# A change to a kernel

A Trainium2 kernel in raw Bass. Each change is traced through the code before it is run; then its result is given, and at the end why.

## The inputs

From the reference program:

~~~python
D_MODEL = 1024
BATCH = 1
SEQ = 512
DEPTH = 1
HEAD_DIM = 64
D_MIX = D_MODEL
A_HEADS = D_MIX // 2 // HEAD_DIM
A_KV = A_HEADS // 4
B_HEADS = D_MIX // 2 // HEAD_DIM
B_KV = B_HEADS // 4
D_A = A_HEADS * HEAD_DIM
D_B = B_HEADS * HEAD_DIM
KV_A = A_KV * HEAD_DIM
KV_B = B_KV * HEAD_DIM
N_HEADS_TOTAL = A_HEADS + B_HEADS
SWA_WINDOW = 128
ATTN_BLOCK = 128
CMP_LEN = 32
CMP_STRIDE = 16
CMP_HIDDEN = 256
SEL_LEN = 64
SEL_TOPK = 16
NSA_WINDOW = 512
NSA_Q_CHUNK = 32
N_NSA_BRANCHES = 3
N_BUCKETS = 32
MAX_DISTANCE = 128
FORCE_BONUS = 1e4
EPS = 1e-6
PROJ_SIZES = (D_A, KV_A, KV_A, D_A,
              D_B, KV_B, KV_B, KV_B, KV_B, KV_B, KV_B, D_B, B_HEADS * N_NSA_BRANCHES)
D_PROJ = sum(PROJ_SIZES)
DEPTH_2 = 2
GRID_W = 64
CTX_LEN = 256
N_MIXERS = 4
NORM_EPS = 1e-6
ROPE_THETA = 10000.0
BLOCK = 128
NEG_INF = -1e30
DIFF_HEADS = D_MODEL // (2 * HEAD_DIM)
DIFF_V_DIM = 2 * HEAD_DIM
DIFF_QK_WIDTH = 2 * DIFF_HEADS * HEAD_DIM
DIFF_V_WIDTH = DIFF_HEADS * DIFF_V_DIM
def setup_inputs(seed=0):
    out = dict(first_inputs(seed))
    for name, value in second_inputs(seed + 1).items():
        if name != "x":
            out[name + "_2"] = value
    return out
def setup_inputs(seed=0):
    import zlib
    import numpy as np
    out = dict(_drawn_inputs(seed))
    spreads = {}
    factors = {'b_ada': 8.0,
     'norm_gain': 5.069,
     'b_nsa_gate': 8.0,
     'q_gain_a': 8.0,
     'k_gain_a': 8.0,
     'sinks': 30.008,
     'q_gain_b': 8.0,
     'k_gain_cmp': 8.0,
     'k_gain_sel': 8.0,
     'k_gain_win': 8.0,
     'cmp_pos_k': 8.0,
     'w_cmp_k1': 4.762,
     'w_cmp_k2': 4.931,
     'rel_bias': 3.548,
     'diff_q_norm_2': 8.0,
     'diff_k_norm_2': 8.0,
     'diff_lam_q1_2': 64.0,
     'diff_lam_k1_2': 64.0,
     'diff_lam_q2_2': 8.0,
     'diff_lam_k2_2': 8.0,
     'diff_subln_2': 30.443,
     'norm2_2': 8.0}
    for name, (base, spread) in spreads.items():
        noise = np.random.default_rng([zlib.crc32(name.encode()), seed]).standard_normal(out[name].shape)
        drawn = base * np.exp(spread * noise) if base else spread * noise
        out[name] = jnp.asarray(drawn.astype(out[name].dtype))
    for name, factor in factors.items():
        out[name] = (out[name] * factor).astype(out[name].dtype)
    return out
~~~

## The kernel

This version passes the check below. Parts that the changes do not touch are left out, as marked.

~~~python
from contextlib import ExitStack
import numpy as np
import concourse.bass as bass
from concourse import mybir
F32 = mybir.dt.float32
F32R = mybir.dt.float32r
ALU = mybir.AluOpType
ACT = mybir.ActivationFunctionType
AX = mybir.AxisListType
P = 128
D = 1024
S = 512
CTX = 256
KEYS = S + CTX
KT = D // P
QT = S // P
HD = 64
# ... lines 18 to 29 left out
V_BADA, V_C, V_C2, V_CC, V_NG, V_N1, V_N2, V_CONV = 0, 24, 32, 40, 48, 56, 72, 88
V_QA, V_KA, V_QB, V_KCMP, V_KSEL, V_KWIN, V_DQ, V_DK, V_SUB, V_LAM = 112, 113, 114, 115, 116, 117, 118, 119, 120, 121
V_ADAB, V_POSK, V_POSV = 128, 224, 240
C_ID, C_BLK, C_ONE, C_ROT, C_MASK, C_HOT, C_HEAD, C_COS, C_SIN = 0, 128, 256, 384, 512, 768, 1408, 1424, 1680
C_KEEP = 768
C_ALL = 1936
STAGES = [
# ... lines 37 to 43 left out
    ("gate", 1, 1, 1, 0, 0),
# ... lines 45 to 49 left out
    ("wo1", 1, 4, 0, 0, 0),
    ("wo2", 1, 4, 0, 0, 0),
    ("ada5", 1, 0, 0, 2, 0),
    ("norm_d", 1, 0, 0, 1, 0),
# ... lines 54 to 66 stand in the diff
]
AFTER_NORM = ("kcvc", "up0", "conv_in", "up1")
def starts():
    g = t = u = n = 0
    out = {}
    for name, it, pg, pt, pu, pn in STAGES:
        out[name] = (g, t, u, n, pg, pt, pu, pn)
        g, t, u, n = g + it * pg, t + it * pt, u + it * pu, n + it * pn
    out["end"] = (g, t, u, n, 0, 0, 0, 0)
    return out
START = starts()
P_Z, P_DIFF, P_UP = START["z"][0], START["diff"][0], START["up0"][0]
SIDE_SLOT = 4
AHEAD = [START[name][0] for name in ("up0", "conv_in", "up1")]
def slot(p):
    for base in AHEAD:
        if base <= p < base + 2:
# ... lines 84 to 105 left out
SUM_BANKS = (3, 4)
# ... lines 107 to 115 left out
KINDS = ("KVQ", "KQV", "KQV", "KQV")
TILES = [(g, k, a) for g in range(GROUPS) for k, a in (NEXT_TILES if g else FIRST_TILES)]
# ... lines 118 to 148 left out
def splits_at(t):
# ... lines 150 to 152 left out
    for b in range(2, 3 * GROUPS):
        first = min(n for n in range(len(TILES)) if block_of(n) == b - 1) if b > 2 else 2
# ... lines 155 to 182 left out
A_SLOTS = 3
# ... lines 184 to 188 left out
class At:
    def __init__(self, stage, i=0):
        self.g0, self.t0, self.u0, self.n0, self.pg, self.pt, self.pu, self.pn = START[stage]
        self.i, self.stage = i, stage
    def first(self):
        return self.stage in AFTER_NORM and self.i == 0
    def panel(self, j):
        return self.g0 + j + self.pg * self.i
    def tile_round(self, t):
        return (self.t0 + t) // 2 + (self.pt // 2) * self.i
    def small(self, u):
        return self.u0 + u + self.pu * self.i
    def norm(self, n):
        return self.n0 + n + self.pn * self.i
def wait(eng, sem, value):
    if isinstance(value, int) and value <= 0:
        return
    eng.wait_ge(sem, value)
def hybrid_then_diff_conv(nc, ins, consts, dist_rows, dist_table, out):
    with ExitStack() as ctx:
        def sb(name, shape, dt=F32, stack=ctx):
            return stack.enter_context(nc.sbuf_tensor(name, shape, dt))
        def sem(name):
            return ctx.enter_context(nc.semaphore(name))
        H = sb("H", [P, KT, S])
        PAD_A = sb("PAD_A", [P, 24])
        WS = sb("WS", [P, 2, 8, P])
# ... lines 216 to 218 left out
        CN = sb("CN", [P, C_KEEP])
        VT = sb("VT", [P, 256])
        AW = sb("AW", [P, A_SLOTS, 1024])
        AA = sb("AA", [P, 2, 1024])
        SQ = sb("SQ", [P, 2, S])
        RAW = sb("RAW", [P, 2, S])
        LT = sb("LT", [P, S])
        RS = sb("RS", [P, 2, S])
# ... lines 227 to 230 left out
        M2 = sb("M2", [P, 12 * 8])
        MC = sb("MC", [P, 2 * 8])
        NS = sb("NS", [P, 8])
        EPSC = sb("EPSC", [P, 1])
        SM = sb("SM", [P, 64])
# ... lines 236 to 238 left out
        GD = sb("GD", [P, 2, HD])
        DS = sb("DS", [P, 116])
        IDENT, BLK, ONES, ROT = (CN[:, c:c + P] for c in (C_ID, C_BLK, C_ONE, C_ROT))
        one = ExitStack()
        with ExitStack() as start_up:
            AB = sb("AB", [P, KT, 2 * D], F32, start_up)
            XS = sb("XS", [P, QT, D], F32, start_up)
            VEC = sb("VEC", [P, 2, P], F32, start_up)
# ... lines 247 to 289 left out
        QD = sb("QD", [P, 2, 2, S], F32, two)
        KD = sb("KD", [P, 2, 2, KEYS], F32, two)
# ... lines 292 to 308 left out
        A3H = sb("A3H", [P, KT, S], F32R, three)
        A3L = sb("A3L", [P, KT, S], F32R, three)
        GH = sb("GH", [P, FT, S], F32R, three)
# ... lines 312 to 326 stand in the diff
        five.close()
        G_QA, G_QB, G_DQ, G_SUB, G_LAM = range(5)
        PS = ctx.enter_context(nc.psum_tensor("PS", [P, 8, S], F32))
# ... lines 330 to 339 left out
        w_hi, w_lo, w_used = sem("w_hi"), sem("w_lo"), sem("w_used")
        tile_done = sem("tile_done")
        acc_free = [sem(f"acc_free{b}") for b in range(2)]
# ... lines 343 to 354 left out
        ln_rs, ln_scale, ln_t, ln_hi, ln_lo = (sem(n) for n in ("ln_rs", "ln_scale", "ln_t", "ln_hi", "ln_lo"))
# ... lines 356 to 374 left out
            "d_half", "d_qk", "d_max", "d_exp", "d_rec", "d_coef", "d_out", "d_pt", "d_pto", "d_pv"))
        o_square, o_small, o_ln, o_root, o_scale, o_taken = (sem(n) for n in (
            "o_square", "o_small", "o_ln", "o_root", "o_scale", "o_taken"))
# ... lines 378 to 383 stand in the diff
        def passes(eng, stage):
            n = [it for name, it, *_ in STAGES if name == stage][0]
            for i in range(n):
                yield At(stage, i), not (stage == last_weights and i == n - 1)
# ... lines 388 to 393 left out
        def weights(p):
            s = slot(p)
            if s == SIDE_SLOT:
                return MH.rearrange("p k (h c) -> p (k h) c", h=2), ML.rearrange("p k (h c) -> p (k h) c", h=2)
            if s >= 9:
                return NH[:, s - 9, :, :], NL[:, s - 9, :, :]
            if s >= 7:
                return QH[:, s - 7, :, :], QL[:, s - 7, :, :]
            return (WH[:, s, :, :], WL[:, s, :, :]) if s < 2 else (XH[:, s - 2, :, :], XL[:, s - 2, :, :])
# ... lines 403 to 426 left out
        def loads_of(p):
            n = 0
            for q in range(p % 2, p + 1, 2):
                four = P_DIFF <= q < P_DIFF + 24 and KINDS[(q - P_DIFF) // 6][(q - P_DIFF) // 2 % 3] != "V"
# ... lines 431 to 438 left out
        def acc(a, t):
            return (a.t0 + t) % 2
        def bank_of(a, t):
            if a.first() and a.stage != "kcvc" and t < 2:
                return 2 + t
            return (a.t0 + t) % 2
# ... lines 445 to 472 left out
        def rows_in(eng, share):
            for v, src in small_rows()[share::2]:
                k, r = v // P, v % P
                if len(src.shape) == 3:
                    dst = VEC[r:r + 1, k, :].rearrange("r (h d) -> r h d", h=2)
                else:
                    dst = VEC[r:r + src.shape[0], k, 0:src.shape[1]]
                eng.dma_start(dst, src).then_inc(vec_in, 16)
        @block.sync
        def _(sp):
# ... lines 483 to 491 left out
            def panel(a, j, src, kts=8, cols=P):
                s = a.panel(j) % 2
                wait(sp, w_lo, 2 * (a.panel(j) - 1))
                sp.dma_start(WS[:, s, 0:kts, 0:cols], src).then_inc(w_loaded[s], 16)
# ... lines 496 to 538 left out
            for half in range(2):
                for c in range(4):
                    p = At("att").panel(8 + c) if half == 0 else At("w_out2").panel(c)
                    wait(sp, w_lo, 2 * (p - 1))
                    stage = WS[:, p % 2, :, :].rearrange("p a b -> p (a b)").rearrange("p (k c) -> p k c", k=4)
# ... lines 544 to 547 left out
            def staged(p, *parts):
                wait(sp, w_lo, 2 * (p - 1))
                stage = WS[:, p % 2, :, :].rearrange("p a b -> p (a b)").rearrange("p (k c) -> p k c", k=4)
                for c, n, src in parts:
                    sp.dma_start(stage[:, :, c:c + n], src).then_inc(w_loaded[p % 2], 16)
            for g in range(GROUPS):
                for kind, name in enumerate(KINDS[g]):
                    base = {"K": D, "V": 2 * D, "Q": 0}[name]
# ... lines 556 to 567 left out
            def ffn(l):
                w = ins["ffn_w_gate_up_2"][l]
                for a, _ in passes(sp, f"up{l}"):
                    panel(a, 0, columns(w, a.i * P))
                    panel(a, 1, columns(w, a.i * P + FF))
                w = ins["ffn_w_down_2"][l]
                for a, _ in passes(sp, f"down{l}"):
                    for j in range(2):
                        for k, kts in enumerate((8, 8, 6)):
                            panel(a, 3 * j + k, columns(w[k * D:k * D + kts * P, :], a.i * (2 * P) + j * P), kts)
# ... lines 578 to 619 left out
        def _(pe):
            mm, tp = pe.matmul, pe.transpose
            def take_panel(a, j):
                pe.wait_ge(w_lo, 2 * (a.panel(j) + 1))
                return slot(a.panel(j))
# ... lines 625 to 644 left out
            def linear(a, j, t, hi, lo, ready=None, base=0):
                b = take_acc(a, t)
                wh, wl = weights(a.panel(j))
                for k in range(KT):
                    if k % 4 == 0:
                        pe.wait_ge(w_lo, 2 * a.panel(j) + 1 + k // 4)
                    if ready is not None:
                        pe.wait_ge(ready, base + k + 1)
                    mm(PS[:, b, :], wl[:, k, :], hi[:, k, 0:S], start=(k == 0), stop=False)
                    mm(PS[:, b, :], wh[:, k, :], lo[:, k, 0:S], start=False, stop=False)
                    m = mm(PS[:, b, :], wh[:, k, :], hi[:, k, 0:S], start=False, stop=(k == KT - 1))
                m.then_inc(w_used, 1)
            def linear_pair(a, hi, lo, base):
                for t in range(2):
                    take_panel(a, t)
                tiles = [(weights(a.panel(t)), take_acc(a, t)) for t in range(2)]
                for k in range(KT):
                    pe.wait_ge(ln_lo, base + k + 1)
                    for (wh, wl), b in tiles:
                        mm(PS[:, b, :], wl[:, k, :], hi[:, k, 0:S], start=(k == 0), stop=False)
                        mm(PS[:, b, :], wh[:, k, :], lo[:, k, 0:S], start=False, stop=False)
# ... lines 666 to 671 stand in the diff
                    m = tp(PS[:, b, tt * P:(tt + 1) * P], src[:, tt, t * P:(t + 1) * P], IDENT)
                m.then_inc(tile_done, 1)
            def add_up(a, u, sums):
                bank = take_small(a, u)
                for f in range(KT):
                    m = mm(bank[:, f:f + 1], sums[:, f * P:(f + 1) * P], ONES[:, 0:1], start=True, stop=True)
# ... lines 678 to 685 left out
            def add_beside(a, u, n, bank):
                pe.wait_ge(part_sum, sums_before(n + 1))
                for f in range(KT):
                    m = mm(PS[:, bank, f:f + 1], AA[:, n % 2, f * P:(f + 1) * P], ONES[:, 0:1], start=True, stop=True)
                m.then_inc(small_done, 1)
            def square_sum(stage, count, beside=0):
                a = At(stage)
                pe.wait_ge(ss_add, count - 1)
                wait(pe, small_free, a.small(0) - beside)
                mm(PS[:, SMALL, :], ONES, SS[:, :], start=True, stop=True).then_inc(small_done, 1)
# ... lines 696 to 787 left out
            pe.wait_ge(acc_free[acc(At("gate"), 0)], At("gate").tile_round(0) + 1)
# ... lines 789 to 927 left out
            def mix_rows(bank, p, t, ks):
                wh, wl = weights(p)
# ... lines 930 to 988 left out
            def fill(n):
# ... lines 990 to 1004 left out
                for half in range(2):
# ... lines 1006 to 1008 left out
                    for k in range(KT):
                        wh, wl = weights(p + k // 4)
                        wh, wl = slab(wh, k % 4), slab(wl, k % 4)
# ... lines 1012 to 1078 left out
            def out_tile(t, half, ks, bank):
                p = At("wo1").g0 + 4 * half + t // 2
                pe.wait_ge(w_lo, 2 * (p + 1))
                wh, wl = weights(p)
# ... lines 1083 to 1140 left out
            for x in range(2):
                pe.wait_ge(wo_res, 8 + WO2_BANK.index(SUM_BANKS[x]) + 1)
                add_beside(At("ada5"), x, 4 + x, SUM_BANKS[x])
            def turn_out(f):
                a = At("down1", f // 2)
                pe.wait_ge(acc_free[acc(a, f % 2)], a.tile_round(f % 2) + 1)
                if f >= 4:
                    pe.wait_ge(out_kept, f - 3)
                for t in range(QT):
# ... lines 1150 to 1161 stand in the diff
                for a, _ in passes(pe, f"down{l}"):
                    for t in range(2):
                        b = take_acc(a, t)
                        for k, kts in enumerate((8, 8, 6)):
                            p = a.panel(3 * t + k)
                            for h in range(2):
                                pe.wait_ge(w_lo, 2 * p + 1 + h)
                                m = product(PS[:, b, :], slot(p), tiles_of(GH), tiles_of(GL), range(4 * h, min(kts, 4 * h + 4)),
                                            8 * k, k == 0 and h == 0, k == 2 and h == 1,
                                            FT * l if a.i == 0 and t == 0 else None)
                            m.then_inc(w_used, 1)
                            if l == 1 and a.i == 3 and t == 1 and k == 0:
                                turn_out(6)
                        if l == 1 and a.i and t == 0:
# ... lines 1176 to 1193 stand in the diff
        def _(act):
            f = act.activation
            def split(a, j, more=True):
                if not more:
                    return
                split_panel(a.panel(j))
            def split_panel(p):
                act.wait_ge(w_loaded[p % 2], loads_of(p))
                if previous(p) is None and P_DIFF <= p < P_UP:
                    act.wait_ge(y_lo, 8)
                elif previous(p) is not None:
                    act.wait_ge(w_used, used_by(previous(p)))
                if p - AHEAD[0] in (0, 1):
                    act.wait_ge(d_pv, UNITS_D)
                if p - AHEAD[1] in (0, 1):
                    act.wait_ge(w_used, At("down0", 3).panel(3) + 1)
                for half in range(2):
                    k = slice(4 * half, 4 * half + 4)
                    f(weights(p)[0][:, k, :], WS[:, p % 2, k, :], ACT.Copy).then_inc(w_hi, 1)
            def panel_done(a, j):
                act.wait_ge(w_used, a.panel(j) + 1)
            def squares(a, t, count, src):
                act.wait_ge(acc_free[acc(a, t)], a.tile_round(t) + 1)
# ... lines 1217 to 1235 left out
            def layer_norm(stage, L, dst, tok, bias, n=S, first_panels=None, tiles=range(KT)):
                if 0 in tiles:
                    root(At(stage), 0, RS[:, 0, 0:n], 1.0 / D, ln_rs, n)
                if first_panels is not None:
                    for j in range(2):
                        split(first_panels, j)
                for k in tiles:
                    act.wait_ge(ln_t, 8 * L + k + 1)
                    f(dst[:, k, tok], RAW[:, k % 2, 0:n], ACT.Identity, bias=bias[:, k:k + 1]).then_inc(ln_hi, 1)
# ... lines 1245 to 1248 left out
            for which, name in enumerate(("diff_q_norm_2", "diff_k_norm_2")):
                for half in range(2):
                    src, dst = ins[name][0], GD[:, which, 32 * half:32 * half + 32]
# ... lines 1252 to 1360 left out
            def exponent(v):
# ... lines 1362 to 1365 left out
                f(ZP[:, v % 4, 0:n], ZP[:, v % 4, 0:n], ACT.Exp, bias=SM[:, 4 + v % 4:5 + v % 4],
                  scale=-1.0, accum_out=SM[:, 8 + v % 16:9 + v % 16]).then_inc(p_exp, 1)
# ... lines 1368 to 1418 left out
            for v in range(N_ATT):
# ... lines 1420 to 1448 left out
                if v == 47:
                    act.wait_ge(ctx_sq, 2)
                    f(DS[:, 2:4], DS[:, 0:2], ACT.Ln, bias=EPSC[:, 0:1], scale=1.0 / D).then_inc(ctx_ln, 1)
                    act.wait_ge(ctx_ln, 1)
                    f(DS[:, 4:6], DS[:, 2:4], ACT.Exp, scale=-0.5).then_inc(ctx_rs, 1)
# ... lines 1454 to 1459 left out
            def residual_square(t):
                act.wait_ge(out_res, t + 1)
                wait(act, ss_add, 6 + t)
                f(SQ[:, t % 2, :], H[:, t, :], ACT.Square).then_inc(h_sq, 1)
            def residual_tile(a, t, per, r, more=True, squared=True):
# ... lines 1465 to 1475 stand in the diff
            split(a, 2)
            residual_square(2)
            residual_square(3)
            split(a, 3)
            split_panel(P_DIFF)
            residual_square(4)
            residual_square(5)
            split_panel(P_DIFF + 1)
            residual_square(6)
            residual_square(7)
            for q in range(2, 4):
                split_panel(P_DIFF + q)
            def norm_half(h):
                for k in range(KT):
                    act.wait_ge(ln_t, 8 + 8 * h + k + 1)
                    f(A2H[:, k, CTX * h:CTX * (h + 1)], RAW[:, k % 2, 0:CTX], ACT.Identity, bias=M2[:, k:k + 1]).then_inc(ln_hi, 1)
# ... lines 1492 to 1514 left out
            def take_turned(what):
# ... lines 1516 to 1523 left out
                dst = (KD if kind == "K" else QD)[:, g % 2, :, 2 * P * a:2 * P * (a + 1)]
                f(dst, PS[:, 1, :].rearrange("p (h t) -> p h t", h=2), ACT.Copy).then_inc(x_free, 1)
            def exponents(u):
# ... lines 1527 to 1529 left out
                for m in range(2):
                    den = DS_DEN1 + u % 2 if m else DS_DEN + u % 8
                    f(E[:, m, :], FLAT[:, 2 * S + m * KEYS:2 * S + (m + 1) * KEYS], ACT.Exp,
                      bias=small(DS_MAX + 2 * (u % 2) + m), accum_out=small(den)).then_inc(d_exp, 1)
# ... lines 1534 to 1559 left out
            for t in range(2, STEPS):
# ... lines 1561 to 1574 left out
                for q in splits_at(t) if not late else []:
                    split_panel(P_DIFF + q)
# ... lines 1577 to 1589 left out
                    split_head(hd)
            for t in range(8):
                act.wait_ge(wo_res, 8 + t + 1)
# ... lines 1593 to 1631 stand in the diff
            def split(a, j, more=True):
                if not more:
                    return
                split_panel(a.panel(j))
            def split_panel(p):
                hi, lo = weights(p)
# ... lines 1638 to 1644 stand in the diff
                dve.wait_ge(h_sq, count + 1)
                wait(dve, ss_add, count - 1)
                tt(SS[:, :], SS[:, :], SQ[:, t % 2, :], ALU.add).then_inc(ss_add, 1)
            def clear_squares(k):
                dve.memset(SS[:, :], 0.0).then_inc(ss_zero, 1)
                dve.wait_ge(ss_zero, k - 1)
            def add_pieces(first, end):
                for i in range(first, end):
                    n, k = divmod(i, KT)
                    name, _, _, with_context = PARTS[n]
                    before, src = sums_before(n), AW[:, i % A_SLOTS, :]
# ... lines 1656 to 1658 left out
                    if k == 0:
                        wait(dve, part_read, n - 1)
                        ts(sums, src, CS[:, c:c + 1], None, ALU.mult).then_inc(part_sum, 1)
                    else:
                        dve.wait_ge(part_sum, before + step * (k - 1) + 1)
                        stt(sums, src, CS[:, c:c + 1], sums, ALU.mult, ALU.add).then_inc(part_sum, 1)
                    if with_context and k == 0:
                        wait(dve, part_cread, n - 1)
                        ts(AC[:, :], src, CS[:, 16:17], None, ALU.mult).then_inc(part_sum, 1)
                    elif with_context:
                        dve.wait_ge(part_sum, before + 2 * k)
                        stt(AC[:, :], src, CS[:, 16 + k:17 + k], AC[:, :], ALU.mult, ALU.add).then_inc(part_sum, 1)
            def take_part(a, u, v, dst, at, read):
# ... lines 1672 to 1674 left out
                bank = PS[:, SIDE if a.stage == "att" else SMALL, :]
                tt(cut(dst, at, 4), bank[:, 0:4], cut(VT, v, 4), ALU.add).then_inc(read, 1)
                tt(cut(dst, at + 4, 4), bank[:, 4:8], cut(VT, v + 4, 4), ALU.add).then_inc(small_free, 1)
            def add_ada():
                both = AA[:, :, :].rearrange("p a n -> p (a n)")
                for k in range(KT):
                    dve.wait_ge(ada_loaded[k], 16)
                    if k == 0:
                        m = ts(both, AB[:, k, :], CS[:, k:k + 1], None, ALU.mult)
                        m.then_inc(ada_used, 1)
                    else:
                        dve.wait_ge(ada_used, 2 * k - 1)
                        for half in range(2):
# ... lines 1688 to 1696 stand in the diff
                    dve.wait_ge(ln_hi, 8 * L + k + 1)
                    stt(lo[:, k, tok], RAW[:, k % 2, 0:n], shift[:, k:k + 1], hi[:, k, tok].bitcast(F32),
                        ALU.add, ALU.subtract).then_inc(ln_lo, 1)
                for k in tiles:
                    if k >= 2:
                        dve.wait_ge(ln_lo, 8 * L + k - 1)
                    stt(RAW[:, k % 2, 0:n], src[:, k, tok], NS[:, k:k + 1], RS[:, rs, tok], ALU.mult, ALU.mult)\
                        .then_inc(ln_t, 1)
                    if k > tiles[0]:
                        low(k - 1)
                low(tiles[-1])
            def take_raw(a, n, src, gain, done, cols=S):
# ... lines 1709 to 1711 left out
                ts(RAW[:, (a.n0 + n) % 2, 0:cols], src, gain, None, ALU.mult).then_inc(done, 1)
            def norm(a, n, dst, done=None, cols=S):
# ... lines 1714 to 1717 left out
                tt(dst, RAW[:, q, 0:cols], RS[:, q, 0:cols], ALU.mult).then_inc(nrm_out, 1)
# ... lines 1719 to 1914 left out
            def fill_raw(i):
                n = fill_norm(i)
                kind, c = FILLS[i]
                gain = qb if kind == "Q" else VT[:, V_KSEL + c - 1:V_KSEL + c]
# ... lines 1919 to 2016 left out
            def take_out(f):
                dve.wait_ge(tile_done, KT + f + 1)
                copy(OUT[:, :, f * P:(f + 1) * P], PS[:, 2 + f % 4, :].rearrange("p (t c) -> p t c", t=QT)).then_inc(out_kept, 1)
# ... lines 2020 to 2025 stand in the diff
                b, h = acc(a, t), one(H, a.i, 2, t)
                by = gate[:, 2 * a.i + t:2 * a.i + t + 1] if isinstance(a.i, int) else gate[:, bass.ds(2 * a.i + t, 1)]
# ... lines 2028 to 2037 stand in the diff
                    if stage == "down0":
                        add_pieces(92 + a.i, 93 + a.i)
            def take_layer_part(stage, u, n, bank=None):
                if bank is None:
                    take_part(At(stage), u, V_ADAB + 8 * (n - 1), M2, 8 * (n - 1), part_read)
                    return
                dve.wait_ge(small_done, At(stage).small(u) + 1)
                c = 8 * (n - 1)
                tt(M2[:, c:c + 8], PS[:, bank, 0:8], VT[:, V_ADAB + c:V_ADAB + c + 8], ALU.add).then_inc(part_read, 1)
                dve.wait_ge(part_read, n + 1)
                dve.memset(MARK[:, 0:1], 0.0).then_inc(small_free, 1)
            def rope_tables():
                dve.wait_ge(rope_in, 32)
                ts(GD[:, 0, :], GD[:, 0, :], 0.125, None, ALU.mult).then_inc(tables, 1)
                dve.wait_ge(tables, 1)
                for which in range(2):
                    for half in range(2):
                        for part in range(2):
                            gain = GD[:, which, 32 * (half if part == 0 else 1 - half):]
                            tt(view(ROPE[:, which, part, HD * half:], [P, 2], [32, 2], [1, 32]),
                               view(ANGLE[:, part, HD * half:], [P, 2], [32, 2], [1, 32]),
                               view(gain, [0, 2], [0, 2], [1, 32]), ALU.mult).then_inc(tables, 1)
# ... lines 2060 to 2109 left out
            def tile_rope(n):
# ... lines 2111 to 2114 left out
                dst = view(RS[:, c % 2, :], [32, 2], [HD, 8], [1, 32])
# ... lines 2116 to 2187 left out
            for t in range(2, STEPS):
# ... lines 2189 to 2221 left out
                for q in splits_at(t):
                    split_panel(P_DIFF + q)
# ... lines 2224 to 2235 left out
                out_residual(t, 1, WO2_BANK[t])
                if t:
                    add_squares(t - 1, 16 + t - 1)
            add_squares(7, 23)
# ... lines 2240 to 2283 stand in the diff
                            ts(CV[:, j, :], CU[:, j, 0:S], wt, None, ALU.mult).then_inc(c_tap, 1)
                        else:
                            stt(CV[:, j, :], CU[:, j, tap:tap + S], wt, CV[:, j, :], ALU.mult, ALU.add).then_inc(c_tap, 1)
                        dve.wait_ge(c_tap, 6 * a.i + (3 * j + tap + 1))
                    split(a, 3 * j + 3)
                    panel_done(a, 3 * j + 2)
                    tt(YT[:, j, :], PS[:, bank_of(a, 3 * j + 2), :], CV[:, j, :], ALU.mult).then_inc(acc_free[bb], 1)
                    dve.wait_ge(y_hi, 16 + 2 * a.i + j + 1)
                    tt(YL[:, 2 * a.i + j, :], YT[:, j, :], YH[:, 2 * a.i + j, :].bitcast(F32), ALU.subtract).then_inc(y_lo, 1)
# ... lines 2293 to 2301 stand in the diff
    c[:, C_ID:C_ID + P] = np.eye(P)
    c[:, C_BLK:C_BLK + P] = np.arange(P)[:, None] // HD == np.arange(P)[None, :] // HD
    c[:, C_ONE:C_ONE + P] = 1.0
# ... lines 2305 to 2324 left out
        for half in range(2):
# ... lines 2326 to 2338 left out
def kernel(**inputs):
# ... lines 2340 to 2343 left out
    for name in _INS:
        a = np.ascontiguousarray(inputs[name])
        arrays[f"in_{name}"] = a
        ins[name] = nc.dram_tensor(f"in_{name}", a.shape, mybir.dt.from_np(a.dtype), kind="ExternalInput").ap()
# ... lines 2348 to 2355 left out
~~~

## The check

Each version is built for the chip and then run in the instruction-level simulator with its race detector on. The run must end, and the outputs must be finite and agree with the reference within bounds. A version can fail by a data race, a semaphore race, a deadlock, NaN or inf, wrong values, a read of memory that it has not written, or a refusal by the build. The simulator fills memory that was never written with NaN and refuses most reads of bytes that still belong to an earlier tile. The race detector takes semaphore waits and drains, with what follows from them, as order. Queue order serves between TensorE's matmuls and transposes, except in the row-tile case below; on another engine it does not order a compute instruction's write after an earlier compute instruction's read, whatever the distance. It also counts as data races, when nothing orders them, two engines on one PSUM bank and 32-partition quadrant, reads included; two matmuls from different row tiles of one tiling mode into one bank and quadrant; and two Pool instructions in which different Q7 cores both read or both write the same 16 partitions, the cores being counted from each operand's start partition. A wait on an engine's compute instruction covers its earlier compute instructions. Most reads of SBUF or PSUM bytes last written under another tensor's name are refused, padding included.

## Change 1, to the kernel above

~~~diff
--- before.py
+++ after.py
@@ -54,13 +54,13 @@
     ("up0", FT, 2, 2, 0, 0),
     ("ada6", 1, 0, 0, 4, 0),
     ("down0", 4, 6, 2, 0, 0),
+    ("norm_e", 1, 0, 0, 1, 0),
     ("ada7a", 1, 0, 0, 1, 0),
-    ("norm_e", 1, 0, 0, 1, 0),
     ("ada7b", 1, 0, 0, 1, 0),
     ("conv_in", 4, 6, 6, 0, 0),
     ("conv_out", 4, 2, 2, 0, 0),
+    ("norm_f", 1, 0, 0, 1, 0),
     ("ada7c", 1, 0, 0, 1, 0),
-    ("norm_f", 1, 0, 0, 1, 0),
     ("up1", FT, 2, 2, 0, 0),
     ("down1", 4, 6, 2, 0, 0),
     ("out", 1, 0, 0, 0, 0),
@@ -312,15 +312,19 @@
         GL = sb("GL", [P, FT, S], F32R, three)
         three.close()
         four = ExitStack()
-        A4H = sb("A4H", [P, KT, S], F32R, four)
-        A4L = sb("A4L", [P, KT, S], F32R, four)
+        X4H = sb("X4H", [P, KT, S], F32R, four)
+        X4L = sb("X4L", [P, KT, S], F32R, four)
         NH = sb("NH", [P, 2, 8, P], F32R, four)
         NL = sb("NL", [P, 2, 8, P], F32R, four)
         YH = sb("YH", [P, KT, S], F32R, four)
         YL = sb("YL", [P, KT, S], F32R, four)
+        A4H = sb("A4H", [P, KT, S], F32R, four)
+        A4L = sb("A4L", [P, KT, S], F32R, four)
         YT = sb("YT", [P, 2, S], F32, four)
         CU = sb("CU", [P, 2, S + 2], F32, four)
         CV = sb("CV", [P, 2, S], F32, four)
+        BP = sb("BP", [P, 2, P], F32, four)
+        BC = sb("BC", [P, 2], F32, four)
         four.close()
         five = ExitStack()
         OUT = sb("OUT", [P, QT, D], F32, five)
@@ -378,6 +382,9 @@
         wo_done, wo_res = sem("wo_done"), sem("wo_res")
         lam_mul, lam_out = sem("lam_mul"), sem("lam_out")
         f_hi, f_lo = sem("f_hi"), sem("f_lo")
+        x_hi, x_lo, bias_part, bias_sum, bias_in, scaled = (sem(n) for n in (
+            "x_hi", "x_lo", "bias_part", "bias_sum", "bias_in", "scaled"))
+        paired = sem("paired")
         c_tap, cu_zero, out_kept, out_sent, last_sent = (sem(n) for n in ("c_tap", "cu_zero", "out_kept", "out_sent", "last_sent"))
         block = ctx.enter_context(nc.Block())
         last_weights = [s[0] for s in STAGES if s[2]][-1]
@@ -666,6 +673,25 @@
                         m = mm(PS[:, b, :], wh[:, k, :], hi[:, k, 0:S], start=False, stop=(k == KT - 1))
                         if k == KT - 1:
                             m.then_inc(w_used, 1)
+            def ahead_pair(a, hi, lo, base, beside):
+                for t in range(2):
+                    take_panel(a, t)
+                    wait(pe, acc_free[acc(a, t)], a.tile_round(t) - 1)
+                tiles = [(weights(a.panel(t)), bank_of(a, t)) for t in range(2)]
+                for k in range(KT):
+                    pe.wait_ge(x_lo, base + k + 1)
+                    for (wh, wl), b in tiles:
+                        mm(PS[:, b, :], wl[:, k, :], hi[:, k, :], start=(k == 0), stop=False)
+                        mm(PS[:, b, :], wh[:, k, :], lo[:, k, :], start=False, stop=False)
+                        m = mm(PS[:, b, :], wh[:, k, :], hi[:, k, :], start=False, stop=(k == KT - 1))
+                        if k == KT - 1:
+                            m.then_inc(w_used, 1)
+                    beside(k)
+            def bias_sums(n):
+                pe.wait_ge(bias_part, 16 * (n + 1))
+                for i in range(2):
+                    m = mm(PS[:, 6, i:i + 1], BP[:, i, :], ONES[:, 0:1], start=True, stop=True)
+                m.then_inc(bias_sum, 1)
             def turn_in(a, t, src, n):
                 b = take_acc(a, t)
                 for tt in range(n):
@@ -1150,12 +1176,22 @@
                     m = tp(PS[:, 2 + f % 4, t * P:(t + 1) * P], H[:, f, t * P:(t + 1) * P], IDENT)
                 m.then_inc(tile_done, 1)
             def ffn(l, count, base):
-                square_sum("norm_d" if l == 0 else "norm_f", count, 2 if l == 0 else 1)
+                def beside(k):
+                    if k == 1:
+                        square_sum("norm_f", count)
+                    elif k == 3:
+                        add_beside(At("ada7c"), 0, 12, SUM_BANKS[1])
+                    elif k == 5:
+                        bias_sums(1)
+                if l == 0:
+                    square_sum("norm_d", count, 2)
                 for a, _ in passes(pe, f"up{l}"):
-                    if a.first():
+                    if a.first() and l == 0:
                         linear_pair(a, A3H, A3L, base)
+                    elif a.first():
+                        ahead_pair(a, A4H, A4L, 8, beside)
                     else:
-                        linear(a, 0, 0, A3H, A3L)
+                        linear(a, 0, 0, A3H, A3L, ln_lo if l and a.i == 1 else None, base)
                         linear(a, 1, 1, A3H, A3L)
                     if l == 0 and a.i in TAKES:
                         add_part(At("ada6"), TAKES.index(a.i), 6 + TAKES.index(a.i))
@@ -1176,18 +1212,23 @@
                             turn_out(2 * a.i - 2)
                             turn_out(2 * a.i - 1)
             ffn(0, 24, 24)
-            add_beside(At("ada7a"), 0, 10, SUM_BANKS[1])
-            square_sum("norm_e", 32, 1)
-            add_beside(At("ada7b"), 0, 11, 5)
+            def beside_conv(k):
+                if k == 1:
+                    square_sum("norm_e", 32)
+                elif k == 3:
+                    add_beside(At("ada7a"), 0, 10, SUM_BANKS[1])
+                elif k == 4:
+                    add_beside(At("ada7b"), 0, 11, 5)
+                elif k == 5:
+                    bias_sums(0)
             for a, _ in passes(pe, "conv_in"):
                 if a.first():
-                    linear_pair(a, A4H, A4L, 32)
+                    ahead_pair(a, X4H, X4L, 0, beside_conv)
                 for j in range(2 if a.first() else 0, 6):
-                    linear(a, j, j, A4H, A4L)
+                    linear(a, j, j, A4H, A4L, ln_lo if a.first() and j == 2 else None, 32)
             for a, _ in passes(pe, "conv_out"):
                 for t in range(2):
                     linear(a, t, t, YH, YL, y_lo if a.i == 0 and t == 0 else None, 16)
-            add_beside(At("ada7c"), 0, 12, SUM_BANKS[1])
             ffn(1, 40, 40)
             turn_out(7)
         @block.scalar
@@ -1465,11 +1506,17 @@
                 for p in range(per):
                     split(a, per * t + p + 1, more or t == 0 or p < per - 1)
                 if squared:
+                    if a.i == 3 and t == 1:
+                        split_panel(a.panel(2 * per + 1))
                     squares(a, t, 2 * a.i + (8 * r + t), one(H, a.i, 2, t))
-            def residual(stage, r, squared=True):
+            def residual(stage, r, squared=None):
                 for a, more in passes(act, stage):
                     for t in range(2):
-                        residual_tile(a, t, a.pg // 2, r, more, squared)
+                        residual_tile(a, t, a.pg // 2, r, more, squared is not None)
+                        if squared is not None:
+                            k = 2 * a.i + t
+                            act.wait_ge(ln_scale, r + 2)
+                            f(squared[:, k, :], H[:, k, :], ACT.Identity, scale=NS[:, k:k + 1]).then_inc(x_hi, 1)
             a = At("w_out2")
             residual_square(0)
             residual_square(1)
@@ -1593,39 +1640,52 @@
                 act.wait_ge(ss_add, 14 + t)
                 f(SQ[:, t % 2, :], H[:, t, :], ACT.Square).then_inc(h_sq, 1)
             def ffn(l, stage, L, shift, r, squared):
-                split(At(f"up{l}"), 1)
+                if l == 0:
+                    split(At("up0"), 1)
                 split(At(f"up{l}"), 2)
                 layer_norm(stage, L, A3H, slice(0, S), M2[:, shift:shift + 8])
                 load_set(SILU)
                 for a, more in passes(act, f"up{l}"):
                     if not a.first():
                         split(a, 1)
-                    panel_done(a, 0)
-                    act.wait_ge(acc_free[acc(a, 1)], a.tile_round(1))
-                    f(SQ[:, 0, :], PS[:, bank_of(a, 0), :], ACT.Silu).then_inc(acc_free[acc(a, 0)], 1)
+                    if a.first() and l:
+                        act.wait_ge(bias_in, 2)
+                        act.wait_ge(scaled, 2)
+                        f(SQ[:, 0, :], SQ[:, 0, :], ACT.Silu, bias=BC[:, 0:1]).then_inc(acc_free[acc(a, 0)], 1)
+                    else:
+                        panel_done(a, 0)
+                        act.wait_ge(acc_free[acc(a, 1)], a.tile_round(1))
+                        f(SQ[:, 0, :], PS[:, bank_of(a, 0), :], ACT.Silu).then_inc(acc_free[acc(a, 0)], 1)
                     split(a, 2, more and not a.first())
-                    act.wait_ge(acc_free[acc(a, 1)], a.tile_round(1) + 1)
+                    if a.first() and l:
+                        act.wait_ge(paired, 2)
+                    else:
+                        act.wait_ge(acc_free[acc(a, 1)], a.tile_round(1) + 1)
                     f(one(GH, a.i), RAW[:, 0, :], ACT.Copy).then_inc(f_hi, 1)
                 if l == 0:
                     load_set(LN_AND_EXP)
                 residual(f"down{l}", r, squared)
-            ffn(0, "norm_d", 3, 24, 3, True)
-            split(At("conv_in"), 1)
+            ffn(0, "norm_d", 3, 24, 3, X4H)
             split(At("conv_in"), 2)
             layer_norm("norm_e", 4, A4H, slice(0, S), M2[:, 48:56])
             for a, _ in passes(act, "conv_in"):
                 for j in range(2):
                     if not (a.first() and j == 0):
                         split(a, 3 * j + 1)
-                    panel_done(a, 3 * j)
-                    f(SQ[:, j, :], PS[:, bank_of(a, 3 * j), :], ACT.Copy).then_inc(acc_free[acc(a, 3 * j)], 1)
+                    if a.first() and j == 0:
+                        act.wait_ge(bias_in, 1)
+                        act.wait_ge(scaled, 1)
+                        f(SQ[:, 0, :], SQ[:, 0, :], ACT.Identity, bias=BC[:, 0:1]).then_inc(acc_free[acc(a, 0)], 1)
+                    else:
+                        panel_done(a, 3 * j)
+                        f(SQ[:, j, :], PS[:, bank_of(a, 3 * j), :], ACT.Copy).then_inc(acc_free[acc(a, 3 * j)], 1)
                     if not (a.first() and j == 0):
                         split(a, 3 * j + 2)
                     split(a, 3 * j + 3)
                     act.wait_ge(acc_free[acc(a, 3 * j + 2)], a.tile_round(3 * j + 2) + 1)
                     f(YH[:, 2 * a.i + j, :], YT[:, j, :], ACT.Copy).then_inc(y_hi, 1)
-            residual("conv_out", 4)
-            ffn(1, "norm_f", 5, 72, 5, False)
+            residual("conv_out", 4, A4H)
+            ffn(1, "norm_f", 5, 72, 5, None)
         @block.vector
         def _(dve):
             tt, ts, stt, copy = dve.tensor_tensor, dve.tensor_scalar, dve.scalar_tensor_tensor, dve.tensor_copy
@@ -1638,7 +1698,23 @@
                 for half in range(2):
                     k = slice(4 * half, 4 * half + 4)
                     dve.wait_ge(w_hi, 2 * p + half + 1)
+                    for n in range(2):
+                        if half and p - AHEAD[1 + n] in (0, 1):
+                            bias_partial(n, p - AHEAD[1 + n], WS[:, p % 2, :, :], M2[:, 48 + 24 * n:56 + 24 * n])
                     tt(lo[:, k, :], WS[:, p % 2, k, :], hi[:, k, :].bitcast(F32), ALU.subtract).then_inc(w_lo, 1)
+            def bias_partial(n, i, w, shift):
+                before = 16 * n + 8 * i
+                if n:
+                    dve.wait_ge(bias_sum, 1)
+                for k in range(KT):
+                    if k == 0:
+                        ts(BP[:, i, :], w[:, k, :], shift[:, k:k + 1], None, ALU.mult).then_inc(bias_part, 1)
+                    else:
+                        dve.wait_ge(bias_part, before + k)
+                        stt(BP[:, i, :], w[:, k, :], shift[:, k:k + 1], BP[:, i, :], ALU.mult, ALU.add).then_inc(bias_part, 1)
+            def bias_taken(n):
+                dve.wait_ge(bias_sum, n + 1)
+                copy(BC[:, :], PS[:, 6, 0:2]).then_inc(bias_in, 1)
             def panel_done(a, j):
                 dve.wait_ge(w_used, a.panel(j) + 1)
             def add_squares(t, count):
@@ -1688,9 +1764,12 @@
                             c = slice(D * half, D * (half + 1))
                             stt(both[:, c], AB[:, k, c], CS[:, k:k + 1], both[:, c], ALU.mult, ALU.add)\
                                 .then_inc(ada_used, 1)
+            def factors(scale, gain):
+                stt(NS[:, :], scale, 1.0, VT[:, gain:gain + 8], ALU.add, ALU.mult).then_inc(ln_scale, 1)
             def layer_norm(L, R, src, hi, lo, tok, scale, shift, gain, rs, n=S, tiles=range(KT)):
                 if R is not None:
-                    stt(NS[:, :], scale, 1.0, VT[:, gain:gain + 8], ALU.add, ALU.mult).then_inc(ln_scale, 1)
+                    if scale is not None:
+                        factors(scale, gain)
                     dve.wait_ge(ln_scale, R + 1)
                     dve.wait_ge(ln_rs, R + 1)
                 def low(k):
@@ -2020,6 +2099,8 @@
             def residual_tile(a, t, per, r, gate, more=True, squared=True):
                 for p in range(per):
                     split(a, per * t + p + 1, more or t == 0 or p < per - 1)
+                if squared and a.i == 3 and t == 1:
+                    split_panel(a.panel(2 * per + 1))
                 if a.stage == "down1" and a.i == 3 and t == 1:
                     take_out(6)
                 panel_done(a, per * t + per - 1)
@@ -2028,10 +2109,15 @@
                 stt(h, PS[:, b, :], by, h, ALU.mult, ALU.add).then_inc(acc_free[b], 1)
                 if squared:
                     add_squares(t, 2 * a.i + (8 * r + t))
-            def residual(stage, r, gate, squared=True):
+            def residual(stage, r, gate, squared=None):
                 for a, more in passes(dve, stage):
                     for t in range(2):
-                        residual_tile(a, t, a.pg // 2, r, gate, more, squared)
+                        residual_tile(a, t, a.pg // 2, r, gate, more, squared is not None)
+                        if squared is not None:
+                            k = 2 * a.i + t
+                            dve.wait_ge(x_hi, 8 * (r - 3) + k + 1)
+                            stt(squared[1][:, k, :], H[:, k, :], NS[:, k:k + 1], squared[0][:, k, :].bitcast(F32),
+                                ALU.mult, ALU.subtract).then_inc(x_lo, 1)
                         if stage == "down1" and a.i and t == 0:
                             take_out(2 * a.i - 2)
                             take_out(2 * a.i - 1)
@@ -2240,44 +2326,63 @@
             take_layer_part("ada5", 0, 4, SUM_BANKS[0])
             take_layer_part("ada5", 1, 5, SUM_BANKS[1])
             def ffn(l, L, part, gain, r, squared):
-                split(At(f"up{l}"), 1)
+                if l == 0:
+                    split(At("up0"), 1)
                 split(At(f"up{l}"), 2)
-                layer_norm(L, L - 1, H, A3H, A3L, slice(0, S), M2[:, 8 * part + 8:8 * part + 16], M2[:, 8 * part:8 * part + 8], gain, 0)
+                layer_norm(L, L - 1, H, A3H, A3L, slice(0, S), None if l else M2[:, 8 * part + 8:8 * part + 16],
+                           M2[:, 8 * part:8 * part + 8], gain, 0)
+                if l:
+                    bias_taken(1)
+                    take_layer_part("ada7c", 0, 12, SUM_BANKS[1])
                 for a, more in passes(dve, f"up{l}"):
                     b0, b1 = acc(a, 0), acc(a, 1)
                     if not a.first():
                         split(a, 1)
                     split(a, 2, more and not a.first())
-                    panel_done(a, 1)
-                    dve.wait_ge(acc_free[b0], a.tile_round(0) + 1)
-                    tt(RAW[:, 0, :], SQ[:, 0, :], PS[:, bank_of(a, 1), :], ALU.mult).then_inc(acc_free[b1], 1)
+                    if a.first() and l:
+                        scaled_pair(a, RAW[:, 0, :])
+                    else:
+                        panel_done(a, 1)
+                        dve.wait_ge(acc_free[b0], a.tile_round(0) + 1)
+                        tt(RAW[:, 0, :], SQ[:, 0, :], PS[:, bank_of(a, 1), :], ALU.mult).then_inc(acc_free[b1], 1)
                     dve.wait_ge(f_hi, a.i + (FT * l + 1))
                     tt(one(GL, a.i), RAW[:, 0, :], one(GH, a.i).bitcast(F32), ALU.subtract).then_inc(f_lo, 1)
                     if l == 0:
                         if a.i in TAKES:
                             take_layer_part("ada6", TAKES.index(a.i), 6 + TAKES.index(a.i))
                         add_pieces(48 + 2 * a.i, 50 + 2 * a.i)
-                if squared:
+                if squared is not None:
                     clear_squares(4)
+                    factors(M2[:, 56:64], V_N1 + 8)
                 residual(f"down{l}", r, M2[:, 8 * part + 16:8 * part + 24], squared)
-            ffn(0, 3, 3, V_N2, 3, True)
+            def scaled_pair(a, dst):
+                panel_done(a, 1)
+                tt(SQ[:, 0, :], PS[:, bank_of(a, 0), :], RS[:, 0, :], ALU.mult).then_inc(scaled, 1)
+                tt(RAW[:, 1, :], PS[:, bank_of(a, 1), :], RS[:, 0, :], ALU.mult).then_inc(acc_free[acc(a, 1)], 1)
+                dve.wait_ge(acc_free[acc(a, 1)], a.tile_round(1) + 1)
+                dve.wait_ge(acc_free[acc(a, 0)], a.tile_round(0) + 1)
+                stt(dst, RAW[:, 1, :], BC[:, 1:2], SQ[:, 0, :], ALU.add, ALU.mult).then_inc(paired, 1)
+            ffn(0, 3, 3, V_N2, 3, (X4H, X4L))
+            split(At("conv_in"), 2)
+            layer_norm(4, 3, H, A4H, A4L, slice(0, S), None, M2[:, 48:56], None, 0)
+            bias_taken(0)
             take_layer_part("ada7a", 0, 10, SUM_BANKS[1])
-            split(At("conv_in"), 1)
-            split(At("conv_in"), 2)
-            layer_norm(4, 3, H, A4H, A4L, slice(0, S), M2[:, 56:64], M2[:, 48:56], V_N1 + 8, 0)
             take_layer_part("ada7b", 0, 11, 5)
             dve.memset(CU[:, :, :], 0.0).then_inc(cu_zero, 1)
             dve.wait_ge(cu_zero, 1)
             for a, _ in passes(dve, "conv_in"):
                 for j in range(2):
                     bc, bu, bb = (acc(a, 3 * j + x) for x in range(3))
-                    if not (a.first() and j == 0):
+                    if a.first() and j == 0:
+                        scaled_pair(a, CU[:, 0, 1:S + 1])
+                        dve.wait_ge(paired, 1)
+                    else:
                         split(a, 3 * j + 1)
                         split(a, 3 * j + 2)
-                    panel_done(a, 3 * j + 1)
-                    dve.wait_ge(acc_free[bc], a.tile_round(3 * j) + 1)
-                    tt(CU[:, j, 1:S + 1], PS[:, bank_of(a, 3 * j + 1), :], SQ[:, j, :], ALU.mult).then_inc(acc_free[bu], 1)
-                    dve.wait_ge(acc_free[bu], a.tile_round(3 * j + 1) + 1)
+                        panel_done(a, 3 * j + 1)
+                        dve.wait_ge(acc_free[bc], a.tile_round(3 * j) + 1)
+                        tt(CU[:, j, 1:S + 1], PS[:, bank_of(a, 3 * j + 1), :], SQ[:, j, :], ALU.mult).then_inc(acc_free[bu], 1)
+                        dve.wait_ge(acc_free[bu], a.tile_round(3 * j + 1) + 1)
                     for tap in range(3):
                         wt = VT[:, bass.ds(2 * a.i + (V_CONV + 8 * tap + j), 1)]
                         if tap == 0:
@@ -2293,9 +2398,9 @@
                     if (a.i, j) in CONV_PIECES:
                         add_pieces(conv_pieces_by(a.i, j), conv_pieces_by(a.i, j) + CONV_PIECES[a.i, j])
             clear_squares(5)
-            residual("conv_out", 4, M2[:, 64:72])
-            take_layer_part("ada7c", 0, 12, SUM_BANKS[1])
-            ffn(1, 5, 9, V_N2 + 8, 5, False)
+            factors(M2[:, 80:88], V_N2 + 8)
+            residual("conv_out", 4, M2[:, 64:72], (A4H, A4L))
+            ffn(1, 5, 9, V_N2 + 8, 5, None)
             take_out(7)
 def constants():
     c = np.zeros((P, C_ALL), np.float32)
~~~

### Trace

1. The diff, hunk by hunk.
- STAGES: `norm_e` moves before `ada7a`, and `norm_f` before `ada7c` (small indices).
- SBUF set four: adds X4H/X4L, moves A4H/A4L, adds BP and BC.
- Semaphores: x_hi, x_lo, bias_part, bias_sum, bias_in, scaled, paired.
- PE: `ahead_pair`, `bias_sums` (PSUM bank 6), `beside` callbacks.
- ACT: extra `split_panel` in the residual tile, a scaled copy of H into X4H/A4H, new waits in `ffn` and conv_in.
- DVE: `bias_partial`, `bias_taken`, `factors`, low half of the scaled copy, `scaled_pair`, and reordered takes.

2. Small indices. Let n be norm_e's new index; ada7a is n+1 and ada7b n+2. PE issues norm_e at k=1, ada7a at k=3, ada7b at k=4. `square_sum("norm_e", 32)` waits small_free >= n, with every earlier result freed. The new STAGES order matches the issue order. For layer 1, norm_f at k=1 and ada7c at k=3 match as well. Closed.

3. Layout of four, as offsets from its start. X4H 0-16 KiB, X4L 16-32, NH 32-40, NL 40-48, YH 48-64, YL 64-80, A4H 80-96, A4L 96-112, YT 112-116, CU to about 120, CV to about 124, BP to about 125, then BC. Taking three to begin with A3H, its four printed buffers are A3H 0-16, A3L 16-32, GH 32-76, GL 76-120 (22 tiles of 2 KiB). Does X4H written in down0 hit live data? It covers A3H/A3L, last read in up0. ACT reaches the write after `squares` waits acc_free of a down0 tile, which DVE gives after w_used of down0; PE completes matmuls in order. BP lies above GL, so partial sums made during down0 touch no gate tile. The full space total cannot be formed from the printed lines.

4. Panels. In down0 pass 3, t=1, per=3: the loop splits panels 4, 5, 6, and the added call splits `a.panel(7)`. Panel 6 is conv_in 0 and panel 7 is conv_in 1. conv_out pass 3, per=1: loop index 2, then 3, which are up1 panels 0 and 1. ACT and DVE split in the same order, and the later explicit `split(...,1)` calls are removed. The ACT wait for conv_in panels on `At("down0", 3).panel(3) + 1` covers GH tiles 0..7, exactly 32-48 KiB, where NH and NL lie. Closed.

5. Bias path. `bias_partial(0, 0)` gives bias_part 8, and the second panel gives 16. `bias_sums(0)` waits 16 and `bias_sums(1)` waits 32. The shift slices M2[48:56] and M2[72:80] are parts 7 and 10 (c = 8(n-1)). Part 10 is taken after norm_e, before up1's panels. BP reuse in round 1 waits bias_sum 1. The DVE copy of PS bank 6 waits bias_sum n+1. Other users of bank 6 are in lines left out.

6. The scaled copy in the residual. ACT reads NS:
`act.wait_ge(ln_scale, r + 2)`
`f(squared[:, k, :], H[:, k, :], ACT.Identity, scale=NS[:, k:k + 1]).then_inc(x_hi, 1)`
For down0, r = 3, so the wait asks ln_scale >= 5. For conv_out, r = 4, and it asks 6. Which DVE instruction brings ln_scale to 5?

7. Count of ln_scale around norm_d. `ffn(0, 3, 3, V_N2, 3, (X4H, X4L))` calls `layer_norm(3, 2, ...)`; scale is not None, so `factors` increments once, followed by `dve.wait_ge(ln_scale, R + 1)`, that is 3. Could earlier left-out lines have raised the count further, so that norm_d's increment is the fourth? Then the wait for 3 would be met before the NS write completes, and `stt(RAW..., NS[:, k:k + 1], ...)` on k=0 would read NS with nothing ordering it. The ln_rs wait does not help: ACT's root follows from squares and PE's small_done, not from the NS write. The Trainium skill's Vector engine page warns that a same-engine read after write is not made safe by the pipeline drain, and this [P,1] scalar operand is its very example. The detector counts waits as order, and the earlier version passed. So the count is 2 before norm_d and 3 after it.

8. The same check with the old norm_e: `layer_norm(4, 3, ...)` incremented once and waited for 4, which agrees with one increment per norm. No printed DVE line between norm_d and the down0 residual other than the new `factors(M2[:, 56:64], V_N1 + 8)` touches ln_scale. Passes of up0 do splits, multiplies, takes and add_pieces. The new `factors` therefore makes ln_scale 4.

9. First trip of down0, i=0, t=0. DVE applies the residual to H[0] and adds its squares (ss_add), then waits `x_hi, 8 * (r - 3) + k + 1` = 1. ACT squares the tile, then waits ln_scale >= 5 with the value at 4. The next increment is `factors(M2[:, 80:88], V_N2 + 8)`, which stands on DVE after all of conv_in. DVE is held at x_hi >= 1, which only this ACT instruction gives. ACT waits for DVE and DVE for ACT. PE goes on with down0 until it needs accumulator or panel releases, and stops too. No other engine increments ln_scale in the printed code.

10. Middle and last trips would meet the same value: r is constant through down0, so k=1..7 also ask 5. In conv_out the count would be 5 against a wait of 6. DVE's x_hi targets are 1..8 and 9..16, consistent with x_lo bases 0 and 8 in `ahead_pair`; only the ln_scale target is one above its producer.

11. Remaining places. In `scaled_pair`, ACT's in-place work on SQ waits scaled n+1, and DVE's final stt waits acc_free of both accumulators, which covers ACT's write. BC is written before `scaled_pair` on DVE and ACT has waited bias_in; DVE's wait on acc_free[acc(a,0)] follows ACT's instruction and so bias_in. RS is held by the earlier ln_rs wait. add_beside for ada7b at k=4 needs piece 95, which DVE adds after down0 pass 3 without needing conv_in. These close.

12. Weighing. The mutual wait in step 9 is independent of timing and lies in the first down0 tile, ahead of every other new use. It rests on the inferred count of 3 after norm_d, which the earlier passing wait fixes. The forecast is a run that stops with ACT at ln_scale >= 5 and DVE at x_hi >= 1. A pass would need an unseen increment that the old waits do not fit.

Verdict before the run: it deadlocks (chance of passing: 21 in 100).

### Result

The version deadlocked.

~~~text
DeadlockException: Deadlock detected!
simulate(): machine quiescent with 49 timeline(s) still parked — deadlock:
  core 0 I-12562: parked on SemWait { wait: SyncWait { sync_type: semaphore, id: 160, ant_name: Some("ln_scale"), wait_mode: sem_ge_imm, wait_value: Some(5), wait_reg: None }, receive_overhead_ns: 8 }
  core 0 I-16027: parked on SemWait { wait: SyncWait { sync_type: semaphore, id: 244, ant_name: Some("x_hi"), wait_mode: sem_ge_imm, wait_value: Some(1), wait_reg: None }, receive_overhead_ns: 7 }
  core 0 I-396: parked on SemWait { wait: SyncWait { sync_type: semaphore, id: 112, ant_name: Some("w_lo"), wait_mode: sem_ge_imm, wait_value: Some(228), wait_reg: None }, receive_overhead_ns: 0 }
[cut]
~~~

## Trying a fix

Steps 6 to 10 found it. `ln_scale` 5 is ACT's `r + 2` with r = 3, and `x_hi` 1 is DVE's wait. `w_lo` 228 needs a later DVE split, so it follows. The target must be `r + 1`: 4 in down0, 5 in conv_out.

~~~diff
--- before.py
+++ after.py
@@ -1516,5 +1516,5 @@
                         if squared is not None:
                             k = 2 * a.i + t
-                            act.wait_ge(ln_scale, r + 2)
+                            act.wait_ge(ln_scale, r + 1)
                             f(squared[:, k, :], H[:, k, :], ACT.Identity, scale=NS[:, k:k + 1]).then_inc(x_hi, 1)
             a = At("w_out2")
~~~

The new `factors` calls bring `ln_scale` to 4 before the down0 residual and to 5 before that of conv_out, so each wait still covers the NS write and can be met. The norms' own waits, 4 and 5, agree. No buffer or increment is added. The risk is a second fault that the stop hid, in `scaled_pair`, PSUM bank 6 or the slots of the up1 panels; the printed orders there close, so a pass is likely. Chance of passing: 84 in 100.

The patched version passed the check.

The run confirms that with `r + 1` the program runs to its end with right values; the patched version was not run on a chip. The patch cures the fault, gives up no overlap and no part of the change, and the one line serves both residuals. The forecast's "the printed orders there close" says too much: the other users of PSUM bank 6 and most of `slot` stand in left-out lines, so for those it was a guess.

## Why change 1 failed

The rule comes from the code: a `wait_ge` target must be reachable by increments that do not themselves depend on that wait. Before the change, the NS write and the `ln_scale` wait stood in one VectorE call, in program order, with target `R + 1`, and the residual had no such wait. This cycle uses semaphores alone, and the Trainium skill's page on debugging hangs lists unsatisfiable semaphore waits as a cause, so a chip would hang too.

The trace in hindsight. The forecast before the change's run was right, and by the real cause. Steps 7 to 9 decided it.

Step 12 is false in "ahead of every other new use": the new `factors` write of NS runs before that tile, as step 8 itself counts.

The starting count of 2 rested on left-out lines and was inferred from the old waits. The parked wait and the passing `r + 1` settle it. Step 5 left the other users of bank 6 open, and the patched version settles that for the checker. Step 10's shortfall in conv_out, 5 against 6, is removed by the same line.

To carry over. When a change adds a wait on another engine's semaphore, or moves the increments that such a wait counts, recount the increments that can arrive by then for each call and its arguments, and check that the producer of the awaited value does not stand behind a wait on the consumer.
